# A change to a kernel

A Trainium2 kernel in raw Bass. Each change is traced through the code before it is run; then its result is given, and at the end why.

## The inputs

From the reference program:

~~~python
D_MODEL = 1024
BATCH = 1
SEQ = 512
DEPTH = 1
GLA_HEADS = 4
GLA_QK = D_MODEL // 2
GLA_V = D_MODEL
GLA_DK = GLA_QK // GLA_HEADS
GLA_DV = GLA_V // GLA_HEADS
GLA_LOWRANK = 16
GLA_LOGIT_NORM = 16.0
HGRN_EXPAND = 128
HGRN_HEADS = D_MODEL // HGRN_EXPAND
HGRN_K = D_MODEL
HGRN_V = D_MODEL
HGRN_DV = HGRN_V // HGRN_HEADS
D_FF = ((8 * D_MODEL // 3 + 255) // 256) * 256
CONV_W = 3
CHUNK = 64
EPS = 1e-6
IN_SIZES = (GLA_QK, GLA_QK, GLA_V, GLA_V, GLA_LOWRANK,
            HGRN_K, HGRN_K, HGRN_V, HGRN_V, D_MODEL, D_MODEL)
D_IN = sum(IN_SIZES)
kernel_name = "hybrid_gla_hgrn2_convffn_adaln"
_drawn_inputs = setup_inputs
def setup_inputs(seed: int = 0) -> dict:
    key = jax.random.key(seed)
    ks = jax.random.split(key, 20)
    def nrm(k, shape, scale):
        return jax.random.normal(k, shape, jnp.float32) * scale
    return {
        "x": nrm(ks[0], (BATCH, SEQ, D_MODEL), 1.0),
        "c": nrm(ks[1], (BATCH, D_MODEL), 1.0),
        "w_ada": nrm(ks[2], (DEPTH, D_MODEL, 6 * D_MODEL), 0.5 * D_MODEL ** -0.5),
        "b_ada": nrm(ks[3], (DEPTH, 6 * D_MODEL), 0.02),
        "norm_mix_w": 1.0 + nrm(ks[4], (DEPTH, D_MODEL), 0.02),
        "w_in": nrm(ks[5], (DEPTH, D_MODEL, D_IN), D_MODEL ** -0.5),
        "w_gk2": nrm(ks[6], (DEPTH, GLA_LOWRANK, GLA_QK), GLA_LOWRANK ** -0.5),
        "b_gk2": nrm(ks[7], (DEPTH, GLA_QK), 0.1),
        "gla_norm_w": 1.0 + nrm(ks[8], (DEPTH, GLA_DV), 0.02),
        "hgrn_lb": nrm(ks[9], (DEPTH + 1, HGRN_K), 0.1),
        "hgrn_norm_w": 1.0 + nrm(ks[10], (DEPTH, HGRN_DV), 0.02),
        "w_out": nrm(ks[11], (DEPTH, D_MODEL, D_MODEL), D_MODEL ** -0.5),
        "norm_ffn_w": 1.0 + nrm(ks[12], (DEPTH, D_MODEL), 0.02),
        "w_up": nrm(ks[13], (DEPTH, D_MODEL, 2 * D_FF), D_MODEL ** -0.5),
        "conv_w": nrm(ks[14], (DEPTH, CONV_W, 2 * D_FF), CONV_W ** -0.5),
        "conv_b": nrm(ks[15], (DEPTH, 2 * D_FF), 0.02),
        "w_down": nrm(ks[16], (DEPTH, D_FF, D_MODEL), D_FF ** -0.5),
        "final_norm_w": 1.0 + nrm(ks[17], (D_MODEL,), 0.02),
    }
def setup_inputs(seed=0):
    import zlib
    import numpy as np
    out = dict(_drawn_inputs(seed))
    spreads = {}
    factors = {'b_ada': 2.736,
     'norm_mix_w': 8.0,
     'w_gk2': 2.728,
     'b_gk2': 8.0,
     'gla_norm_w': 27.145,
     'hgrn_lb': 8.0,
     'hgrn_norm_w': 22.985,
     'norm_ffn_w': 22.748,
     'conv_b': 21.99,
     'final_norm_w': 8.503}
    for name, (base, spread) in spreads.items():
        noise = np.random.default_rng([zlib.crc32(name.encode()), seed]).standard_normal(out[name].shape)
        drawn = base * np.exp(spread * noise) if base else spread * noise
        out[name] = __import__('jax').numpy.asarray(drawn.astype(out[name].dtype))
    for name, factor in factors.items():
        out[name] = (out[name] * factor).astype(out[name].dtype)
    return out
~~~

## The kernel

This version passes the check below. Parts that the changes do not touch are left out, as marked.

~~~python
from contextlib import ExitStack
import concourse.bass as bass
from concourse import mybir
F32 = mybir.dt.float32
F32R = mybir.dt.float32r
BF16 = mybir.dt.bfloat16
U32 = mybir.dt.uint32
ALU = mybir.AluOpType
ACT = mybir.ActivationFunctionType
P = 128
D = 1024
T = 512
KT = D // P
# ... lines 14 to 16 left out
GROUPS = 4
# ... lines 18 to 22 left out
LOGIT_NORM = 16.0
# ... lines 24 to 34 left out
S_A, S_HQ, S_B = 8, 12, 14
RING, RAW = 6, 3
AHEAD = 4
PIECES = KT // 2
# ... lines 39 to 55 stand in the diff
EXEC = [(g, n) for g in range(GROUPS) for n in RUNS[g]]
SPLIT_AT = ({1: ((0, 6),), 6: ((0, 7), (1, 2)), 7: ((0, 12), (1, 3)), 12: ((0, 13), (1, 4)), 13: ((1, 0), (1, 1))},
            {0: ((1, 5),), 1: ((1, 6),), 2: ((1, 7),), 6: ((2, 2),), 7: ((1, 12), (2, 3)), 12: ((1, 13), (2, 4)),
             13: ((2, 0), (2, 1))},
# ... lines 60 to 63 left out
SPLITS = [(0, 0), (0, 1)] + [m for g in range(GROUPS) for n in RUNS[g] for m in SPLIT_AT[g].get(n, ())]
FIRST = PIECES + NG
# ... lines 66 to 68 left out
assert U_OUT % RING == 0 and sorted(SPLITS[:-2]) == sorted(EXEC)
# ... lines 70 to 92 left out
P11, PT1, PT2, P22, PT3, P21, PT4 = range(7)
WU = (NP + 1) // 2
# ... lines 95 to 145 left out
def slot_free(g, n):
    u = exec_of(g, n) if g < GROUPS else U_OUT
    if g < GROUPS and quad_of(n) is not None:
# ... lines 149 to 154 left out
    return PIECES + max(j for j in range(NG) if g_slot(j) == w_slot(g, n)) + 1
def act_count(g, n):
    i = EXEC.index((g, n))
    return TT + sum(not S_HQ <= m < S_B for _, m in EXEC[:i + 1])
def dve_count(g, n):
    i = EXEC.index((g, n))
    return sum(m >= S_A for _, m in EXEC[:i + 1])
def g_end(q, p):
    return 2 * G_PASSES.index((q, p)) + 1
# ... lines 164 to 175 stand in the diff
assert len(ADA_AT) == GROUPS * KT
def ada_rows_at(g, n):
    return [r for r, at in enumerate(ADA_AT) if at == (g, n)]
def build(nc, x, c, w_ada, b_ada, norm_mix_w, w_in, w_gk2, b_gk2, gla_norm_w, hgrn_lb, hgrn_norm_w,
          w_out, norm_ffn_w, w_up, conv_w, conv_b, w_down, final_norm_w, out):
    ctx = ExitStack()
    with ctx:
        def sem(name):
            return ctx.enter_context(nc.semaphore(name))
        def sbuf(stack):
            def alloc(name, shape, dt=F32):
                return stack.enter_context(nc.sbuf_tensor(name, shape, dt))
# ... lines 188 to 190 left out
        w_hi = sb("w_hi", [P, RING, KT, P], F32R)
        w_lo = sb("w_lo", [P, RING, KT, P], F32R)
# ... lines 193 to 196 left out
        ident = sb("ident", [P, P])
# ... lines 198 to 238 left out
        sg = sm("sg", [P, 2, T])
# ... lines 240 to 258 left out
        stack = sm("stack", [P, 32])
# ... lines 260 to 266 left out
        g_gate = sg_("g_gate", [P, 2 * TT, 2 * P])
# ... lines 268 to 291 left out
        load_in = [sem(f"load_in{i}") for i in range(TT + PIECES)]
# ... lines 293 to 297 left out
        ada0_in = [sem(f"ada0_in{i}") for i in range(PIECES)]
# ... lines 299 to 320 left out
        lr_done = sem("lr_done")
# ... lines 322 to 326 left out
        stack_made = sem("stack_made")
        ada_folded = sem("ada_folded")
        ada_summed = sem("ada_summed")
        h_full_made = sem("h_full_made")
        h_hi_made = sem("h_hi_made")
        h_lo_made = sem("h_lo_made")
        hi_made = sem("hi_made")
        lo_made = sem("lo_made")
        proj_done = sem("proj_done")
# ... lines 336 to 340 left out
        a_made = sem("a_made")
        t_made = sem("t_made")
        stashed = sem("stashed")
        folded = sem("folded")
        side_sig = sem("side_sig")
        side_weighed = sem("side_weighed")
# ... lines 347 to 370 left out
        sides_made = sem("sides_made")
        gated = sem("gated")
# ... lines 373 to 404 left out
        t_added = [sem(f"t_added{i}") for i in range(WU)]
# ... lines 406 to 444 left out
        def g_dest(x):
            q, p, b = G_TILES[x]
            kind, g = QUADS[2 * q + (p in (GS4, GS3))]
            t = b + 2 * (p in (GS3, GA22))
            return kind, (side_a if kind == "A" else side_b)(g, t)
        def block_at(q, k, i):
            at = G_PLACES[q][k]
            if at == 0:
                return raw[:, i].rearrange("p k c -> p (k c)").rearrange("p (a b) -> p a b", b=T)
            if at == 1:
                return (raw[:, 2] if i == 0 else g_blocks[:, 0].rearrange("p a b -> p (a b)").rearrange("p (k c) -> p k c", c=P)
                        ).rearrange("p k c -> p (k c)").rearrange("p (a b) -> p a b", b=T)
            if at == 2:
                return g_blocks[:, 1 + i]
            return g_blocks[:, 3] if i == 0 else g_block4[:]
        def block_count(q, k, i):
            at = G_PLACES[q][k]
            s_ = 2 * at + i
            return load_in[s_], (16 if s_ < TT else 32) + 32 * (q + 1)
# ... lines 464 to 468 left out
        def flat(ap):
            return ap.rearrange("p a b -> p (a b)")
        def wide_w(ring, j):
            return ring[:, g_slot(j)].rearrange("p k c -> p (k c)")
        def left_full(a):
            k0, t0 = ((0, T // 2), (0, 0), (4, 0), (4, T // 2))[a]
            return h_full[:, k0:k0 + 4, t0:t0 + T // 2]
# ... lines 476 to 520 left out
        def _(sp):
# ... lines 522 to 539 left out
            def load(u, src, free):
                if free is not None:
                    sp.wait_ge(lo_made, free)
                sp.dma_start(raw[:, raw_slot(u)], src).then_inc(raw_in[raw_slot(u)], 16)
            def block_load(q, k, i):
                if q:
                    done = {0: GA22, 1: GS3, 2: GS4, 3: G21}[G_PLACES[q - 1].index(G_PLACES[q][k])]
                    sp.wait_ge(lo_made, PIECES + g_end(q - 1, done) + i)
                for half in range(2):
                    sp.dma_start(block_at(q, k, i)[:, :, half * 2 * P:(half + 1) * 2 * P], block_src(q, k, i, half)
                                 ).then_inc(block_count(q, k, i)[0], 16)
            def block_free(place):
                done = {0: GA22, 1: GS3, 2: GS4, 3: G21}[G_PLACES[PAIRS - 1].index(place)]
                return PIECES + g_end(PAIRS - 1, done) + 1
# ... lines 554 to 558 left out
            def ada_load(r):
                if r >= GROUPS * KT:
# ... lines 561 to 563 left out
                else:
                    sp.wait_ge(side_sig, NT)
                    sp.wait_ge(side_weighed, NT)
                sp.dma_start(ada_w[:, r % 2], wada_v[:, r % KT, (2 + r // KT) * D:(3 + r // KT) * D]
# ... lines 568 to 589 stand in the diff
                unit_load(g, n)
            ada_load(0)
            ada_load(1)
            def group_loads(g):
                for n in RUNS[g]:
                    for m in SPLIT_AT[g].get(n, ()):
# ... lines 596 to 598 left out
                        elif u < U_OUT + 2:
# ... lines 600 to 608 left out
            for j in range(KT):
                if j >= 2:
                    out_load(j)
                if j == 2:
                    sp.wait_ge(o_done, 3 * GROUPS)
                    sp.wait_ge(rn_made, 2 * GROUPS)
# ... lines 615 to 636 left out
            for i in range(WU):
                u = U_DOWN + i
                sp.wait_ge(lo_made, u - RAW + 1)
                sp.dma_start(wide(raw[:, raw_slot(u)], i), down_rows(0, i, left)).then_inc(raw_in[raw_slot(u)], 16)
            for i in (3, 4, 5, 0, 1, 2):
                if i >= 3:
                    sp.wait_ge(prod_made, FT)
                else:
                    sp.wait_ge(lo_made, U_DOWN + WU)
                sp.dma_start(t_three(i), down_rows(1, i, right)).then_inc(r22_in, 16)
            for i in range(WU):
                sp.wait_ge(lo_made, U_DOWN + place(PT3, i) + 1)
# ... lines 649 to 660 left out
        def _(pool):
            pool.memset(ones[:], 1.0).then_inc(const_made, 1)
            pool.memset(ident[:], 0.0).then_inc(const_made, 1)
# ... lines 664 to 667 left out
            def row(dst, src, n):
                pool.dma_start(rows[dst % P:dst % P + n, dst // P, :], src).then_inc(rows_in, 16)
# ... lines 670 to 702 left out
            def gate_mul(x, dest, sig, weighed):
                pool.wait_ge(*sig)
                pool.tensor_tensor(sg[:, x % 2, 0:2 * P], sg[:, x % 2, 0:2 * P], sg[:, x % 2, 2 * P:T], ALU.mult
                                   ).then_inc(sides_made, 1)
# ... lines 707 to 716 stand in the diff
                gate_mul(NT + j, side_a(g, j) if j < TT else side_b(g, j - TT), (taken_act, act_count(g, n)),
                         (taken_dve, dve_count(g, n)))
            def add_block(q, k, i, dst, done):
                for half in range(2):
                    pool.dma_start(dst[:, :, half * 2 * P:(half + 1) * 2 * P], block_src(q, k, i, half), accum_op=ALU.add
                                   ).then_inc(done, 16)
# ... lines 723 to 750 stand in the diff
                    pool.wait_ge(taken_dve, dve_count(g - 1, S_HQ))
                    times_q(g - 1, 1, qry[:, 0])
                    pool.wait_ge(taken_dve, dve_count(g - 1, S_HQ + 1))
                    times_q(g - 1, 2, qry[:, 1])
# ... lines 755 to 759 left out
            g = GROUPS - 1
# ... lines 761 to 784 left out
            def add_rows(dst, k_half, i, cols_, done):
                f0 = k_half * NP + 2 * i
                pool.dma_start(dst, wdown_v[f0:f0 + len(pairs(i)), :, cols_].rearrange("f p n -> p f n"),
                               accum_op=ALU.add).then_inc(done, 16)
# ... lines 789 to 795 left out
            for i in range(WU):
                pool.wait_ge(lo_made, U_DOWN + place(PT1, i) + 1)
                add_rows(t_sum(i), 1, i, right, t_added[i])
            for i in range(WU):
                pool.wait_ge(lo_made, U_DOWN + place(PT2, i) + 1)
                add_rows(t_sum(i), 1, i, left, t_added[i])
            for i in range(WU):
                pool.wait_ge(lo_made, U_DOWN + place(P22, i) + 1)
# ... lines 804 to 807 left out
        def _(act):
            def split_hi(u, count, free):
                act.wait_ge(raw_in[raw_slot(u)], count)
                if free is not None:
                    act.wait_ge(proj_done, free)
                act.activation(w_hi[:, slot(u)].rearrange("p k c -> p (k c)"),
                               raw[:, raw_slot(u)].rearrange("p k c -> p (k c)"), ACT.Copy).then_inc(hi_made, 1)
            def split_hi_g(g, n):
                u = split_of(g, n)
                act.wait_ge(raw_in[raw_slot(u)], 16 * raw_count(u))
                act.wait_ge(proj_done, slot_free(g, n))
                act.activation(w_hi[:, w_slot(g, n)].rearrange("p k c -> p (k c)"),
# ... lines 820 to 829 stand in the diff
                    pass
                elif j < RING:
                    act.wait_ge(proj_done, PIECES)
                else:
                    act.wait_ge(proj_done, PIECES + j - RING + 1)
                act.activation(wide_w(w_hi, j), flat(block_at(q, G_BLOCK[p], i)), ACT.Copy).then_inc(hi_made, 1)
            def comb_high(a):
                act.wait_ge(a_made, a + 1)
                if a == 0:
                    act.wait_ge(ada0_summed, PIECES)
                act.activation(comb_hi[:, a], left_full(a), ACT.Copy, scale=-1.0 if a == 1 else 1.0).then_inc(p_hi_made, 1)
            def stash_product(q, p):
                at = G_STASHED.index(p)
                act.wait_ge(proj_done, PIECES + g_end(q, p) + 1)
                act.wait_ge(p_lo_made, (2, 2, 4)[at])
                act.wait_ge(a_made, 4)
                if q:
                    gone = g_tile(q - 1, (G21, GS3, GS4)[at]) + 2
                    act.wait_ge(side_weighed, gone)
                    act.wait_ge(side_sig, gone)
                for b in range(2):
                    act.activation(stash[:, at, b], ps[:, g_banks(q, p)[b]], ACT.Copy).then_inc(stashed, 1)
            def side_sigmoids(q, p):
                for b in range(2):
                    x = g_tile(q, p) + b
                    if p == GA22:
                        act.wait_ge(side_weighed, x + 1)
                        src = ps[:, g_banks(q, p)[b]]
                    else:
                        act.wait_ge(folded, g_folds(q, p) - 1 + b)
                        src = stash[:, (G21, GS3, GS4).index(p), b]
                    if x >= 2:
                        act.wait_ge(gated, x - 1)
                    else:
                        act.wait_ge(lo_made, PIECES)
                    act.activation(sg[:, x % 2], src, ACT.Sigmoid).then_inc(side_sig, 1)
# ... lines 866 to 874 left out
            def first_hi(i):
                act.wait_ge(w_first_in[i], 32)
                act.activation(w_hi[:, 0:4, 2 * i:2 * i + 2].rearrange("p u k c -> p k u c"),
                               w_first[:, 2 * i:2 * i + 2], ACT.Copy).then_inc(hi_made, 1)
# ... lines 879 to 900 left out
            for k in range(KT):
# ... lines 902 to 905 left out
                act.activation(h_full[:, k], xs[:, k % 2], ACT.Identity, bias=ada[:, k:k + 1]
                               ).then_inc(h_full_made, 1)
# ... lines 908 to 915 left out
            act.wait_ge(lr_done, 1)
            act.activation(lrT[:, :], ps[:, B_MISC], ACT.Copy).then_inc(lr_taken, 1)
            for t in range(TT):
# ... lines 919 to 938 stand in the diff
                if h == 2:
                    act.wait_ge(o_done, g * 3 + 1)
                else:
                    act.wait_ge(o_done, g * 3)
                act.activation(kp[:, s, 0:CARRIED + CHUNK], d_last[:, s, 0:CARRIED + CHUNK], ACT.Exp, scale=-inv).then_inc(exp_made, 1)
                act.activation(decay[:, h], bcum[:, s, CHUNK - 1::CHUNK], ACT.Exp, scale=inv).then_inc(exp_made, 1)
                act.activation(ks[:, s], d_ref[:, s], ACT.Exp, scale=-inv).then_inc(exp_made, 1)
                act.activation(qs[:, s], d_ref[:, s], ACT.Exp, scale=inv).then_inc(exp_made, 1)
                act.activation(qe[:, s, CHUNK:T], bcum[:, s, CHUNK:T], ACT.Exp, scale=inv).then_inc(exp_made, 1)
            def softplus(g):
                act.wait_ge(z_made, g + 1)
                act.activation(lg[:, 1], lg[:, 0], ACT.Abs).then_inc(soft_step, 1)
                act.wait_ge(soft_step, g * 3 + 1)
                act.activation(lg[:, 1], lg[:, 1], ACT.Exp, scale=-1.0).then_inc(soft_step, 1)
                act.wait_ge(soft_step, g * 3 + 2)
                act.activation(lg[:, 1], lg[:, 1], ACT.Ln, bias=one_c).then_inc(soft_step, 1)
# ... lines 955 to 993 left out
            def merged_hi(ks, tok, n):
                act.wait_ge(merged_made, 6)
                act.wait_ge(proj_done, U_OUT - NU + n + 1)
# ... lines 997 to 1002 left out
            def evacuate(g, n):
                act.wait_ge(proj_done, exec_of(g, n) + 1)
# ... lines 1005 to 1026 left out
                else:
                    j = n - S_A if n < S_HQ else n - S_B + TT
                    act.wait_ge(gated, NT + j - 1)
                    act.activation(sg[:, (NT + j) % 2], bank, ACT.Sigmoid).then_inc(taken_act, 1)
            def group(g):
                p, last = g - 1, g == GROUPS - 1
                for n in RUNS[g]:
                    splits = SPLIT_AT[g].get(n, ())
                    if n == S_HQ and not last:
                        split_hi_g(*splits[0])
# ... lines 1037 to 1039 left out
                    if n == 10 and last or n == S_HQ + 1 and not last:
                        if not last:
                            split_hi_g(*SPLIT_AT[g][n][0])
                        exps(g, 1, 1.0)
                    if n == 11 and last or n == S_HQ + 1 and not last:
# ... lines 1045 to 1052 stand in the diff
                        take_kT(p, 2)
                    if g and n == 3:
                        exps(g, 0, 1.0 / LOGIT_NORM)
                    if g and n == 4:
# ... lines 1057 to 1068 left out
                    if not (n == S_HQ + 1 and not last):
                        for m in splits:
                            split_hi_g(*m)
                    if g and n == 2:
                        softplus(g)
                    if last and n == 16:
                        merged_hi(slice(0, 6), slice(0, EARLIER), 15)
                        hgrn_rms(g)
# ... lines 1077 to 1085 stand in the diff
            def split_u(u):
                split_hi(u, 16 * raw_count(u), u - 5)
            split_hi(U_OUT + 2, 16 * raw_count(U_OUT + 2), U_OUT)
            split_hi(U_OUT + 3, 16 * raw_count(U_OUT + 3), U_OUT)
            act.wait_ge(mt_done, GROUPS * TT)
# ... lines 1091 to 1124 left out
            def conv_unit(r, m):
# ... lines 1126 to 1129 left out
                act.wait_ge(proj_done, r * 6 + u + 1)
# ... lines 1131 to 1145 left out
            def left_high(m):
# ... lines 1147 to 1149 left out
                elif p == PT1:
                    act.wait_ge(s1_made, q + 1)
                elif p == PT2:
                    act.wait_ge(s2_made, q + 1)
                elif p == P22:
                    act.wait_ge(s4_made, q + 1)
                elif p == PT3:
                    act.wait_ge(s3_made, q + 1)
                act.wait_ge(proj_done, left_free(m))
                act.activation(left_part(h_hi, m), left_of(p, k0, k1), ACT.Copy).then_inc(p_hi_made, 1)
            def down_hi(j):
                p, i = DOWN[j]
                u = U_DOWN + j
                if p == P11:
# ... lines 1164 to 1170 stand in the diff
                        act.wait_ge(r_added[i % RAW], 16 * (i // RAW + 1))
                    elif p == P22:
                        act.wait_ge(r22_in, 16 * WU)
                    else:
                        act.wait_ge(r21_in[i % RAW], 16 * (i // RAW + 1))
                    src = t_three(i)
                act.wait_ge(proj_done, u - 5)
                act.activation(wide(w_hi[:, slot(u)], i), src, ACT.Copy).then_inc(hi_made, 1)
# ... lines 1179 to 1193 left out
            for m in range(2):
# ... lines 1195 to 1199 left out
                act.wait_ge(proj_done, u + 1)
# ... lines 1201 to 1238 left out
        def _(dve):
            def split_lo(u, count):
                dve.wait_ge(hi_made, count)
                dve.tensor_tensor(w_lo[:, slot(u)].rearrange("p k c -> p (k c)"),
                                  raw[:, raw_slot(u)].rearrange("p k c -> p (k c)"),
                                  w_hi[:, slot(u)].rearrange("p k c -> p (k c)").bitcast(F32),
                                  ALU.subtract).then_inc(lo_made, 1)
# ... lines 1246 to 1253 left out
            def ada0_finish(i):
# ... lines 1255 to 1258 left out
                dve.tensor_tensor(part(ada[:, 0:16]),
                                  ps[:, 3 if i else 1, 0:P].rearrange("p (a b c) -> p a b c", b=2, c=32)[:, :, :, 0],
                                  part(vecs[:, V_BADA:V_BADA + 16]), ALU.add).then_inc(ada0_made, 1)
                dve.wait_ge(ada0_made, 2 * i + 1)
                dve.scalar_tensor_tensor(out=a_mix[:, k0:k0 + 2], in0=ada[:, 8 + k0:10 + k0], scalar=1.0,
                                         in1=vecs[:, V_NMIX + k0:V_NMIX + k0 + 2],
                                         op0=ALU.add, op1=ALU.mult).then_inc(ada0_made, 1)
                dve.wait_ge(ada0_made, 2 * i + 2)
            def x_scaled(k):
                if k >= 2:
                    dve.wait_ge(h_full_made, k - 1)
# ... lines 1270 to 1277 left out
            def first_lo(i):
                dve.wait_ge(hi_made, i + 1)
                part = w_hi[:, 0:4, 2 * i:2 * i + 2].rearrange("p u k c -> p k u c")
                dve.tensor_tensor(w_lo[:, 0:4, 2 * i:2 * i + 2].rearrange("p u k c -> p k u c"),
                                  w_first[:, 2 * i:2 * i + 2], part.bitcast(F32), ALU.subtract).then_inc(lo_made, 1)
# ... lines 1283 to 1287 left out
            def inverses(a, b, count):
                dve.wait_ge(start_act, count)
                dve.tensor_scalar(rst[:, a:b], ssq[:, a:b], 1.0 / D, EPS, ALU.mult, ALU.add).then_inc(start_dve, 1)
# ... lines 1291 to 1327 left out
            dve.tensor_tensor(lbt[:, 1], l0, lbt[:, 0], ALU.subtract).then_inc(start_dve, 1)
            dve.tensor_tensor(lbt[:, 2], l1, lbt[:, 0], ALU.subtract).then_inc(start_dve, 1)
            def block_lo(j):
                q, p, i = G_UNITS[j]
                dve.wait_ge(hi_made, PIECES + j + 1)
                dve.tensor_tensor(wide_w(w_lo, j), flat(block_at(q, G_BLOCK[p], i)), wide_w(w_hi, j).bitcast(F32),
                                  ALU.subtract).then_inc(lo_made, 1)
# ... lines 1335 to 1337 left out
            dve.tensor_tensor(lbt[:, 3], lbt[:, 1], lbt[:, 2], ALU.add).then_inc(start_dve, 1)
# ... lines 1339 to 1343 left out
            dve.tensor_scalar(omlb, lb, -1.0, 1.0, ALU.mult, ALU.add).then_inc(start_dve, 1)
            dve.wait_ge(gk2_in, 4 * 16)
            def decays(g, h, b):
# ... lines 1347 to 1352 left out
                src = lg[:, max(h - 1, 0)]
                dve.tensor_tensor_scan(bcum[:, b], scan_mask[:], src, 0.0, ALU.mult, ALU.add).then_inc(scan_made, 1)
                dve.wait_ge(scan_made, g * 3 + h + 1)
                for dst, at in ((d_last, CHUNK - 1), (d_ref, CHUNK // 2 - 1)):
                    dve.tensor_tensor(dst[:, b].rearrange("p (c t) -> p c t", t=CHUNK), b3,
                                      b3[:, :, at:at + 1].to_broadcast([P, NCH, CHUNK]),
                                      ALU.subtract).then_inc(d_made, 1)
# ... lines 1360 to 1414 left out
            def weigh(g, n):
                dve.wait_ge(taken_act, act_count(g, n))
                src = ps[:, bank_of(g, n), 0:2 * P]
# ... lines 1418 to 1423 left out
            def g_fold(q, p):
                at, bank = (G21, GS3, GS4).index(p), g_banks(q, p)
                dve.wait_ge(proj_done, PIECES + g_end(q, p) + 1)
                dve.wait_ge(stashed, g_stash(q, G_STASHED[at]) + 2)
                for b in range(2):
                    if p == G21:
                        ins = dve.tensor_tensor(stash[:, at, b], ps[:, bank[b]], stash[:, at, b], ALU.add)
                    else:
                        ins = dve.scalar_tensor_tensor(out=stash[:, at, b], in0=stash[:, at, b], scalar=-1.0, in1=ps[:, bank[b]],
                                                       op0=ALU.mult, op1=ALU.subtract)
                    ins.then_inc(folded, 1)
            def g_weigh(q, p):
                for b in range(2):
                    x = g_tile(q, p) + b
                    if p == GA22:
                        dve.wait_ge(proj_done, PIECES + g_end(q, p) + 1)
                        src = ps[:, g_banks(q, p)[b], 0:2 * P]
                    else:
                        dve.wait_ge(folded, g_folds(q, p) - 1 + b)
                        src = stash[:, (G21, GS3, GS4).index(p), b, 0:2 * P]
                    kind, dest = g_dest(x)
                    weighed_side(dest, kind, src).then_inc(side_weighed, 1)
            def g_out(q, p):
# ... lines 1447 to 1462 stand in the diff
                    dve.scalar_tensor_tensor(out=comb_lo[:, a], in0=left_full(a), scalar=-1.0, in1=comb_hi[:, a].bitcast(F32),
                                             op0=ALU.mult, op1=ALU.subtract).then_inc(p_lo_made, 1)
                else:
                    dve.tensor_tensor(comb_lo[:, a], left_full(a), comb_hi[:, a].bitcast(F32), ALU.subtract
                                      ).then_inc(p_lo_made, 1)
            def gla_y(g, t):
                dve.wait_ge(rn_made, g * 2 + 1)
                dve.wait_ge(gated, NT + t + 1 if g == GROUPS - 1 else NT)
                dve.scalar_tensor_tensor(out=side_a(g, t), in0=o_of(0, t), scalar=rn[:, t:t + 1], in1=side_a(g, t),
                                         op0=ALU.mult, op1=ALU.mult).then_inc(y_made, 1)
            def hgrn_y(g, t):
                dve.wait_ge(rn_made, g * 2 + 2)
                dve.wait_ge(gated, NT + TT + t + 1 if g == GROUPS - 1 else NT)
# ... lines 1476 to 1480 left out
            def ada_row_of(r):
# ... lines 1482 to 1491 left out
                if m == KT - 1:
                    dve.wait_ge(ada_used, r + 1)
                    dve.tensor_reduce(ada_t[:, g], ada_acc[:].rearrange("p (b j) -> p b j", j=32),
                                      mybir.AxisListType.X, ALU.add, apply_transpose=True).then_inc(ada_folded, 1)
            def gla_z(g):
                dve.wait_ge(z_done, g + 1)
                dve.tensor_scalar(lg[:, 0], ps[:, MISC_Z], vecs[:, bass.ds(g + V_BGK, 1)], None, ALU.add
                                  ).then_inc(z_made, 1)
            def gla_decays(g):
                dve.wait_ge(soft_step, g * 3 + 3)
                dve.scalar_tensor_tensor(out=lg[:, 0], in0=lg[:, 0], scalar=0.0, in1=lg[:, 1],
                                         op0=ALU.min, op1=ALU.subtract).then_inc(la_made, 1)
                dve.wait_ge(la_made, g + 1)
                decays(g, 0, 0)
            def merged_lo(ks, tok, count):
                dve.wait_ge(m_hi_made, count)
                dve.tensor_tensor(h_lo[:, ks, tok], merged[:, ks, tok], h_hi[:, ks, tok].bitcast(F32), ALU.subtract
                                  ).then_inc(m_lo_made, 1)
            def split_lo_g(g, n):
                u = split_of(g, n)
                dve.wait_ge(hi_made, u + 1)
                dve.tensor_tensor(w_lo[:, w_slot(g, n)].rearrange("p k c -> p (k c)"),
                                  raw[:, raw_slot(u)].rearrange("p k c -> p (k c)"),
                                  w_hi[:, w_slot(g, n)].rearrange("p k c -> p (k c)").bitcast(F32),
                                  ALU.subtract).then_inc(lo_made, 1)
            def next_gk2(g):
                if g:
                    dve.wait_ge(z_done, g)
# ... lines 1520 to 1557 stand in the diff
                    if g and n == 2:
                        states(p, 1)
                        states(p, 2)
                        mask_scores(p, 1)
# ... lines 1562 to 1574 left out
                        states(g, 0)
                    if late:
                        split_lo_g(*SPLIT_AT[g][n][0])
                        if g == 0:
# ... lines 1579 to 1584 stand in the diff
                        for m in SPLIT_AT[g].get(n, ()):
                            split_lo_g(*m)
                    if g and n == 4 or g == 0 and n == 6:
                        dve.wait_ge(taken_act, act_count(g, 1))
# ... lines 1589 to 1608 left out
                    if S_HQ <= n < S_B:
                        silu(g, n - S_HQ)
                    elif n >= S_A:
                        weigh(g, n)
# ... lines 1613 to 1622 stand in the diff
            hgrn_y(GROUPS - 1, TT - 1)
            split_lo(U_OUT + 2, U_OUT + 3)
            split_lo(U_OUT + 3, U_OUT + 4)
            for k in (6, 7):
                dve.wait_ge(m_hi_made, k - 1)
                dve.tensor_tensor(h_lo[:, k], ps[:, B_STATE + k - 6], h_hi[:, k].bitcast(F32), ALU.subtract
                                  ).then_inc(m_lo_made, 1)
            dve.wait_ge(ada_summed, 1)
            dve.tensor_tensor(ada[:, 16:48], ps[:, B_O, 0:32], vecs[:, V_BADA + 16:V_BADA + 48], ALU.add
# ... lines 1632 to 1635 left out
            dve.scalar_tensor_tensor(out=a_ffn, in0=ada[:, 32:40], scalar=1.0, in1=vecs[:, V_NFFN:V_NFFN + 8],
                                     op0=ALU.add, op1=ALU.mult).then_inc(a_ffn_made, 1)
# ... lines 1638 to 1642 left out
            def squares_sum(j):
# ... lines 1644 to 1646 left out
                dve.tensor_tensor(rn2[:], rn2[:], n_tmp[:, (j - 1) % 2], ALU.add).then_inc(sq2_summed, 1)
            for j in range(KT):
# ... lines 1649 to 1658 left out
                dve.wait_ge(proj_done, U_OUT + max(j, 1) + 1)
# ... lines 1660 to 1684 left out
            def taps(r, m, b, end):
                ch = r * 3 + (m // 2) + (m % 2) * FT if end is None else end + (m % 2) * FT
                dve.wait_ge(conv_a, r * 6 + b + 1)
                dve.scalar_tensor_tensor(out=conv[:, m, 1:T], in0=ps[:, m, 0:T - 1],
                                         scalar=vecs[:, bass.ds(ch + V_TAP1, 1)], in1=conv[:, m, 1:T],
                                         op0=ALU.mult, op1=ALU.add).then_inc(conv_b_, 1)
                dve.wait_ge(conv_b_, r * 6 + b + 1)
                dve.scalar_tensor_tensor(out=conv[:, m, 2:T], in0=ps[:, m, 0:T - 2],
                                         scalar=vecs[:, bass.ds(ch + V_TAP0, 1)], in1=conv[:, m, 2:T],
                                         op0=ALU.mult, op1=ALU.add).then_inc(conv_made, 1)
# ... lines 1695 to 1708 left out
            def down_lo(j):
                p, i = DOWN[j]
                u = U_DOWN + j
                src = wide(raw[:, raw_slot(u)], i) if p == P11 else t_sum(i) if p in (PT1, PT2, PT4) else t_three(i)
                dve.wait_ge(hi_made, u + 1)
                dve.tensor_tensor(wide(w_lo[:, slot(u)], i), src, wide(w_hi[:, slot(u)], i).bitcast(F32), ALU.subtract
                                  ).then_inc(lo_made, 1)
# ... lines 1716 to 1720 left out
            def s2(q):
                k0, k1 = A_RANGES[q]
                dve.wait_ge(p_lo_made, LEFT0 + A_OF[PT1, q] + 1)
                dve.scalar_tensor_tensor(out=left_of(PT2, k0, k1), in0=left_of(PT2, k0, k1), scalar=-1.0,
                                         in1=left_of(P11, k0, k1), op0=ALU.mult, op1=ALU.subtract).then_inc(s2_made, 1)
            def s4(q):
# ... lines 1727 to 1730 left out
                dve.scalar_tensor_tensor(out=left_of(P22, k0, k1), in0=left_of(P21, k0, k1), scalar=-1.0,
                                         in1=left_of(PT2, k0, k1), op0=ALU.mult, op1=ALU.subtract).then_inc(s4_made, 1)
            def s3(q):
                k0, k1 = A_RANGES[q]
                dve.wait_ge(s4_made, q + 1)
                dve.wait_ge(p_lo_made, LEFT0 + A_OF[PT2, q] + 1)
                dve.scalar_tensor_tensor(out=left_of(PT3, k0, k1), in0=left_of(PT3, k0, k1), scalar=-1.0,
                                         in1=left_of(PT4, k0, k1), op0=ALU.mult, op1=ALU.subtract).then_inc(s3_made, 1)
# ... lines 1739 to 1750 left out
            def fold(n):
                p, i, half, plus = FOLDS[n]
                dve.wait_ge(proj_done, U_DOWN + place(p, WU - 1) + 1)
# ... lines 1754 to 2240 left out
~~~

## The check

Each version is built for the chip and then run in the instruction-level simulator with its race detector on. The run must end, and the outputs must be finite and agree with the reference within bounds. A version can fail by a data race, a semaphore race, a deadlock, NaN or inf, wrong values, a read of memory that it has not written, or a refusal by the build. The simulator fills memory that was never written with NaN and refuses most reads of bytes that still belong to an earlier tile.

## Change 1, to the kernel above

~~~diff
--- before.py
+++ after.py
@@ -39,17 +39,17 @@
 QUADS = [("A", 0), ("A", 1), ("A", 2), ("B", 0), ("B", 1), ("B", 2)]
 PAIRS = len(QUADS) // 2
 G11, GS1, GS2, GS4, GS3, G21, GA22 = range(7)
-G_PASSES = ([(0, p) for p in (G11, G21, GS1, GS2, GS4, GS3)] + [(1, G11), (0, GA22)]
-            + [(1, p) for p in (GS1, GS2, GS4, GS3, G21, GA22)]
-            + [(2, p) for p in (G11, GS1, GS2, GS4, GS3, G21, GA22)])
+G_PASSES = ([(0, G11), (0, G21), (1, G11)] + [(0, p) for p in (GS1, GS2, GS4, GS3)] + [(1, G21), (0, GA22)]
+            + [(1, p) for p in (GS1, GS2, GS4, GS3)] + [(2, G11), (1, GA22)]
+            + [(2, p) for p in (GS1, GS2, GS4, GS3, G21, GA22)])
 G_UNITS = [(q, p, i) for q, p in G_PASSES for i in range(2)]
 NG = len(G_UNITS)
 G_TILES = [(q, p, b) for q, p in G_PASSES if p in (GS4, GS3, G21, GA22) for b in range(2)]
 NT = len(G_TILES)
 G_STASHED = (G11, GS1, GS2)
-G_SUMS = {GS1: (0, 1), GS2: (0, 2)}
 G_BLOCK = {G11: 0, GS1: 0, GS2: 0, GA22: 0, GS3: 1, GS4: 2, G21: 3}
-G_PLACES = ((0, 2, 3, 1), (1, 3, 2, 0), (2, 3, 0, 1))
+G_PLACES = ((0, 2, 3, 1), (1, 2, 0, 3), (3, 2, 0, 1))
+G_ORDER = ((0, 3, 2, 1), (0, 3, 1, 2), (0, 2, 1, 3))
 G_X, G_Y, G_Z = ((6, 7), (4, 5), (6, 7)), (0, 1), (2, 3)
 LEFT0 = 4
 RUNS = ((0, 1, 6, 7, 12, 13), tuple(range(8)) + (12, 13), tuple(range(8)) + (12, 13), tuple(range(NU)))
@@ -164,12 +164,18 @@
 def g_tile(q, p):
     return G_TILES.index((q, p, 0))
 def g_stash(q, p):
-    return 6 * q + 2 * G_STASHED.index(p)
+    return 2 * [at for at in G_PASSES if at[1] in G_STASHED].index((q, p))
 def g_folds(q, p):
     return sum(pp != GA22 for _, pp, _ in G_TILES[:g_tile(q, p)]) + 2
-def g_added(q):
-    return 32 * (q + 1)
-G_END = {g_end(q, p): (q, p) for q, p in G_PASSES}
+def g_added(q, p):
+    return 32 * (q + 1) if p == GS3 else 64 * q + (32 if p == GS1 else 64)
+G_OUTS = (GS4, GS3, G21, GA22)
+STASH_AT = {g_end(q, p) + RING + {(0, G11): 1, (1, G11): 3}.get((q, p), 0): (q, p) for q, p in G_PASSES if p in G_STASHED}
+FOLD_STEP = {g_end(q, p) + RING + {(0, G21): 2}.get((q, p), 0): (q, p) for q, p in G_PASSES if p in G_OUTS}
+SIG_STEP = {j + 1: at for j, at in FOLD_STEP.items()}
+GATE_STEP = {j + 3: at for j, at in FOLD_STEP.items()}
+COMB_STEP = {4: 0, 6: 1, 8: 2, 10: 3}
+assert len(STASH_AT) == 3 * PAIRS and len(FOLD_STEP) == 4 * PAIRS
 ADA_STEPS = {0: (7, 7, 12, 13), 1: (1, 2, 3, 3, 4, 4, 5, 6), 2: (1, 2, 3, 3, 4, 4, 5, 6),
              3: (1, 2, 3, 3, 4, 4, 5, 6, 8, 9, 10, 11)}
 ADA_AT = [(g, n) for g in range(GROUPS) for n in ADA_STEPS[g]]
@@ -568,22 +574,24 @@
                              ).then_inc(ada_in[r % 2], 16)
             sp.wait_ge(x_turned, 2 * TT)
             sp.wait_ge(start_act, 8)
-            for k in (0, 3):
+            for k in G_ORDER[0][:2]:
                 for i in range(2):
                     block_load(0, k, i)
             sp.wait_ge(hi_made, PIECES)
-            for k in (1, 2):
+            for k in G_ORDER[0][2:]:
                 for i in range(2):
                     if k == 2 and i == 1:
                         sp.wait_ge(lo_made, PIECES)
                     block_load(0, k, i)
             sp.dma_start(gnw_b[:], gla_norm_w.to_broadcast([P, 2 * P])).then_inc(nw_in, 16)
             sp.dma_start(hnw_b[:], hgrn_norm_w.to_broadcast([P, P])).then_inc(nw_in, 16)
+            for i in range(2):
+                block_load(1, 0, i)
             sp.wait_ge(xT_made_act, 2)
             sp.wait_ge(xT_made_dve, X_DVE)
             sp.dma_start(xT_dram, xT[:]).then_inc(xT_out, 16)
             for q in range(1, PAIRS):
-                for k in (0, 1, 2, 3):
+                for k in G_ORDER[q][2 - q:]:
                     for i in range(2):
                         block_load(q, k, i)
             for g, n in SPLITS[:RAW]:
@@ -707,10 +715,6 @@
                 pool.wait_ge(*weighed)
                 pool.wait_ge(sides_made, x + 1)
                 pool.tensor_tensor(dest, dest, sg[:, x % 2, 0:2 * P], ALU.mult).then_inc(gated, 1)
-            def g_gates(q, p):
-                for b in range(2):
-                    x = g_tile(q, p) + b
-                    gate_mul(x, g_dest(x)[1], (side_sig, x + 1), (side_weighed, x + 1))
             def last_gate(j):
                 n = S_A + j if j < TT else S_B + j - TT
                 g = GROUPS - 1
@@ -723,28 +727,17 @@
             def both(g, t):
                 pool.wait_ge(y_made, g * 3 * TT + TT + 2 * t + 2)
                 pool.tensor_tensor(side_a(g, t), side_a(g, t), side_b(g, t), ALU.add).then_inc(summed, 1)
-            pool.wait_ge(h_full_made, KT)
-            pool.wait_ge(lr_done, 1)
-            pool.tensor_tensor(left_full(0), left_full(3), left_full(0), ALU.subtract).then_inc(a_made, 1)
-            pool.wait_ge(a_made, 1)
-            pool.tensor_tensor(left_full(1), left_full(0), left_full(1), ALU.add).then_inc(a_made, 1)
-            pool.wait_ge(a_made, 2)
-            pool.tensor_tensor(left_full(2), left_full(1), left_full(2), ALU.subtract).then_inc(a_made, 1)
-            pool.tensor_tensor(left_full(3), left_full(1), left_full(3), ALU.subtract).then_inc(a_made, 1)
             for j in range(NG):
-                if j - RING in G_END and G_END[j - RING][1] in (GS4, GS3, G21, GA22):
-                    g_gates(*G_END[j - RING])
-                if j + 2 < NG and G_UNITS[j + 2][1] == GS1:
-                    q, p, i = G_UNITS[j + 2]
-                    pool.wait_ge(t_made, 4 * q + i + 1)
+                q, p, i = G_UNITS[j]
+                if p == G11:
+                    pool.wait_ge(lo_made, PIECES + j + 1)
+                    add_block(q, 1, i, block_at(q, 0, i), t_added[2 + i])
+                    pool.wait_ge(*block_count(q, 1, i))
                     add_block(q, 2, i, block_at(q, 1, i), t_added[i])
-                q, p, i = G_UNITS[j]
                 if p == GS2:
                     pool.wait_ge(lo_made, PIECES + j + 1)
                     add_block(q, 3, i, block_at(q, 0, i), t_added[2 + i])
-            for p in (GS3, G21, GA22):
-                g_gates(PAIRS - 1, p)
-            pool.wait_ge(proj_done, PIECES + NG)
+            pool.wait_ge(proj_done, PIECES + g_end(PAIRS - 1, GS4) + 1)
             pool.memset(sT[:], 0.0).then_inc(mask_made, 1)
             for g in range(GROUPS):
                 if g:
@@ -820,10 +813,10 @@
                                raw[:, raw_slot(u)].rearrange("p k c -> p (k c)"), ACT.Copy).then_inc(hi_made, 1)
             def block_hi(j):
                 q, p, i = G_UNITS[j]
-                if p in G_SUMS:
-                    act.wait_ge(t_made, 4 * q + 2 * (p == GS2) + i + 1)
-                elif p in (GS3, GA22):
-                    act.wait_ge(t_added[i if p == GS3 else 2 + i], g_added(q))
+                if p == GS2:
+                    act.wait_ge(t_made, 2 * q + i + 1)
+                elif p in (GS1, GS3, GA22):
+                    act.wait_ge(t_added[i if p == GS3 else 2 + i], g_added(q, p))
                 else:
                     act.wait_ge(*block_count(q, G_BLOCK[p], i))
                 if j < 2:
@@ -919,20 +912,13 @@
                 act.wait_ge(proj_done, t + 1)
                 act.activation(v[:, t], ps[:, V_BANKS[t]], ACT.Copy).then_inc(taken_act, 1)
             for j in range(2, NG):
-                if j - RING in G_END and G_END[j - RING][1] in G_STASHED:
-                    stash_product(*G_END[j - RING])
-                q, p, i = G_UNITS[j]
-                if q == 0 and i == 0 and p in (GS1, GS2, GS4, GS3):
-                    comb_high((GS1, GS2, GS4, GS3).index(p))
+                if j in STASH_AT:
+                    stash_product(*STASH_AT[j])
+                if j in COMB_STEP:
+                    comb_high(COMB_STEP[j])
                 block_hi(j)
-                if j - RING - 1 in G_END and G_END[j - RING - 1][1] in (GS4, GS3, G21, GA22):
-                    side_sigmoids(*G_END[j - RING - 1])
-            split_hi_g(0, 0)
-            side_sigmoids(PAIRS - 1, GS4)
-            split_hi_g(0, 1)
-            side_sigmoids(PAIRS - 1, GS3)
-            side_sigmoids(PAIRS - 1, G21)
-            side_sigmoids(PAIRS - 1, GA22)
+                if j in SIG_STEP:
+                    side_sigmoids(*SIG_STEP[j])
             def exps(g, h, inv):
                 s = h % 2
                 act.wait_ge(d_made, g * 6 + 2 * h + 2)
@@ -1045,8 +1031,6 @@
                         exps(g, 2, 1.0)
                         if not last:
                             split_hi_g(*SPLIT_AT[g][n][1])
-                    if g == 0 and n == 6:
-                        exps(g, 0, 1.0 / LOGIT_NORM)
                     if g and n == 0:
                         gla_rms(p)
                         take_kT(p, 1)
@@ -1077,9 +1061,16 @@
                     if last and n == 17:
                         merged_hi(slice(0, 6), slice(EARLIER, EARLY), 16)
                         merged_hi(slice(0, 2), slice(EARLY, T), 17)
+                    if g == 0 and n == 1:
+                        exps(g, 0, 1.0 / LOGIT_NORM)
                     evacuate(g, n)
-                    if g == 0 and n == 0:
-                        softplus(g)
+            side_sigmoids(PAIRS - 1, GS4)
+            split_hi_g(0, 0)
+            split_hi_g(0, 1)
+            side_sigmoids(PAIRS - 1, GS3)
+            side_sigmoids(PAIRS - 1, G21)
+            softplus(0)
+            side_sigmoids(PAIRS - 1, GA22)
             for g in range(GROUPS):
                 group(g)
             merged_hi(slice(2, 6), slice(EARLY, T), 17)
@@ -1164,7 +1155,7 @@
                     act.wait_ge(raw_in[raw_slot(u)], 16 * raw_count(u))
                     src = wide(raw[:, raw_slot(u)], i)
                 elif p in (PT1, PT2, PT4):
-                    act.wait_ge(t_added[i], {PT1: 16, PT2: 32, PT4: 48}[p] + (g_added(PAIRS - 1) if i < 4 else 0))
+                    act.wait_ge(t_added[i], {PT1: 16, PT2: 32, PT4: 48}[p] + (g_added(PAIRS - 1, GS3 if i < 2 else GA22) if i < 4 else 0))
                     src = t_sum(i)
                 else:
                     if p == PT3:
@@ -1447,16 +1438,29 @@
                 if p != GA22:
                     g_fold(q, p)
                 g_weigh(q, p)
+            def g_gate(q, p):
+                for b in range(2):
+                    x = g_tile(q, p) + b
+                    dve.wait_ge(side_sig, x + 1)
+                    dve.tensor_tensor(sg[:, x % 2, 0:2 * P], sg[:, x % 2, 0:2 * P], sg[:, x % 2, 2 * P:T], ALU.mult
+                                      ).then_inc(sides_made, 1)
+                for b in range(2):
+                    x = g_tile(q, p) + b
+                    dest = g_dest(x)[1]
+                    dve.wait_ge(side_weighed, x + 1)
+                    dve.wait_ge(sides_made, x + 1)
+                    dve.tensor_tensor(dest, dest, sg[:, x % 2, 0:2 * P], ALU.mult).then_inc(gated, 1)
             def g_sum(j):
                 q, p, i = G_UNITS[j]
-                a, b = G_SUMS[p]
-                if p == GS1:
-                    dve.wait_ge(lo_made, PIECES + 2 * G_PASSES.index((q, G11)) + i + 1)
-                else:
-                    dve.wait_ge(lo_made, PIECES + 2 * G_PASSES.index((q, GS1)) + i + 1)
-                dve.wait_ge(*block_count(q, b, i))
-                dve.tensor_tensor(flat(block_at(q, a, i)), flat(block_at(q, a, i)), flat(block_at(q, b, i)), ALU.add
+                dve.wait_ge(lo_made, PIECES + 2 * G_PASSES.index((q, GS1)) + i + 1)
+                dve.wait_ge(*block_count(q, 2, i))
+                dve.tensor_tensor(flat(block_at(q, 0, i)), flat(block_at(q, 0, i)), flat(block_at(q, 2, i)), ALU.add
                                   ).then_inc(t_made, 1)
+            def left_sum(a):
+                src, op = ((3, ALU.subtract), (0, ALU.add), (1, ALU.subtract), (1, ALU.subtract))[a]
+                if a in (1, 2):
+                    dve.wait_ge(a_made, a)
+                dve.tensor_tensor(left_full(a), left_full(src), left_full(a), op).then_inc(a_made, 1)
             def comb_low(a):
                 dve.wait_ge(p_hi_made, a + 1)
                 if a == 1:
@@ -1520,38 +1524,47 @@
                 dve.tensor_copy(gk2_g[:], gk2[:, g * P:(g + 1) * P]).then_inc(gk2_made, 1)
             next_gk2(0)
             for j in range(2, NG):
-                if j - RING in G_END and G_END[j - RING][1] in (GS4, GS3, G21, GA22):
-                    if j - RING == min(g_end(0, p) for p in (GS4, GS3, G21)):
+                if j in FOLD_STEP:
+                    if j == min(FOLD_STEP):
                         dve.wait_ge(nw_in, 32)
                         for w_b in (gnw_b, hnw_b):
                             dve.tensor_scalar(w_b[:], w_b[:], qscale, None, ALU.mult).then_inc(nw_made, 1)
                         dve.wait_ge(nw_made, 2)
                         dve.wait_ge(xT_out, 16)
-                    g_out(*G_END[j - RING])
-                q, p, i = G_UNITS[j]
-                if q == 0 and i == 0 and p in (GS1, GS2, GS4, GS3):
-                    comb_low((GS1, GS2, GS4, GS3).index(p))
+                    g_out(*FOLD_STEP[j])
+                if j in COMB_STEP:
+                    comb_low(COMB_STEP[j])
                 block_lo(j)
-                if j + 2 < NG and G_UNITS[j + 2][1] in G_SUMS:
+                if j == 2:
+                    dve.wait_ge(h_full_made, KT)
+                    dve.wait_ge(lr_done, 1)
+                if j + 2 in COMB_STEP:
+                    left_sum(COMB_STEP[j + 2])
+                if j + 2 < NG and G_UNITS[j + 2][1] == GS2:
                     g_sum(j + 2)
-            split_lo_g(0, 0)
-            g_out(PAIRS - 1, GS3)
-            split_lo_g(0, 1)
-            g_out(PAIRS - 1, G21)
-            g_out(PAIRS - 1, GA22)
+                if j in GATE_STEP:
+                    g_gate(*GATE_STEP[j])
+            for j in range(NG, NG + RING + 3):
+                if j in FOLD_STEP:
+                    g_out(*FOLD_STEP[j])
+                if j in GATE_STEP:
+                    g_gate(*GATE_STEP[j])
+                if j == NG:
+                    split_lo_g(0, 0)
+                if j == NG + 2:
+                    split_lo_g(0, 1)
+                if j == max(FOLD_STEP) - 1:
+                    gla_z(0)
             dve.wait_ge(mask_made, 5)
-            dve.wait_ge(side_sig, NT)
-            dve.tensor_reduce(stack[:], ident[:].rearrange("p (b j) -> p j b", j=32),
-                              mybir.AxisListType.X, ALU.add).then_inc(stack_made, 1)
             def group(g):
                 p, last = g - 1, g == GROUPS - 1
                 for n in RUNS[g]:
                     late = n == S_HQ + 1 and not last
                     if g == 0 and n == 0:
-                        gla_z(0)
                         next_gk2(1)
-                    if g == 0 and n == 1:
                         gla_decays(0)
+                        dve.tensor_reduce(stack[:], ident[:].rearrange("p (b j) -> p j b", j=32),
+                                          mybir.AxisListType.X, ALU.add).then_inc(stack_made, 1)
                     if g and n == 1:
                         for t in range(TT):
                             gla_y(p, t)
@@ -1579,6 +1592,7 @@
                             states(g, 0)
                         decays(g, 2, 0)
                         times_k(g, 1)
+                        gla_z(g + 1)
                         times_k(g, 2)
                         split_lo_g(*SPLIT_AT[g][n][1])
                     else:
@@ -1613,10 +1627,8 @@
                     if n == 16:
                         for t in range(TT - 1):
                             hgrn_y(g, t)
-                    if late:
-                        gla_z(g + 1)
-                        if g + 2 < GROUPS:
-                            next_gk2(g + 2)
+                    if late and g + 2 < GROUPS:
+                        next_gk2(g + 2)
             for g in range(GROUPS):
                 group(g)
             merged_lo(slice(2, 6), slice(EARLY, T), 4)
~~~

### Trace

1. Hunks in order.
- Constants: `G_PASSES` moves `(1, G11)` to index 2, `(1, G21)` to 7 and `(2, G11)` to 13. `G_PLACES` changes, `G_ORDER` is new and `G_SUMS` goes.
- Helpers: `g_stash` counts by pass order, `g_added` takes `p`, and the tables `STASH_AT`, `FOLD_STEP`, `SIG_STEP`, `GATE_STEP` and `COMB_STEP` are new.
- sp: block loads follow `G_ORDER`, and `block_load(1, 0, i)` moves ahead of the `xT_dram` store.
- pool: `g_gates` and the four `a_made` subtractions and additions leave. Adds into blocks 0 and 1 are issued at G11 units, on `t_added[2 + i]` and `t_added[i]`. The `sT` memset waits for (2, GS4).
- act: `block_hi` waits, the stash/comb/sigmoid schedule, `exps`, `softplus(0)` and the `t_added` base of `down_hi` change.
- dve: `g_gate`, `left_sum`, the `g_sum` change, a new loop and tail, and moves of `gla_z`, `gla_decays` and the `stack` reduce.

2. Pass ends with the new order. `g_end` is `2 * index + 1`: (0,G11)=1, (0,G21)=3, (1,G11)=5, (0,GS1)=7, (0,GS2)=9, (0,GS4)=11, (0,GS3)=13, (1,G21)=15, (0,GA22)=17, (1,GS1)=19, (1,GS2)=21, (1,GS4)=23, (1,GS3)=25, (2,G11)=27, (1,GA22)=29, (2,GS1)=31, (2,GS2)=33, (2,GS4)=35, (2,GS3)=37, (2,G21)=39, (2,GA22)=41. NG=42 and RING=6. `STASH_AT` holds 8, 14, 13, 15, 25, 27, 33, 37, 39: nine distinct keys. `FOLD_STEP` holds 11, 17, 19, 21, 23, 29, 31, 35, 41, 43, 45, 47: twelve keys. The assert holds.

3. Early loads. `block_load(1, 0, i)` has place 1, and pair 0 used place 1 for k=3, so `done` is G21. The wait is `lo_made >= PIECES + 3 + i`, which units 2 and 3 supply. Those units need `block_count(0, 3, i)`, loaded second in `G_ORDER[0]`. Nothing there needs sp to pass first, so this load does not block.

4. Does the stash order agree with `g_stash`? It numbers (0,G11)=0, (1,G11)=2, (0,GS1)=4, (0,GS2)=6. Act runs step 13, which is (0,GS1), before step 14, which is (1,G11). The fold of (1,G21) at DVE step 21 therefore waits only for 4. However, the fold of (0,GS4) at step 17 already waited for 8, and by then (1,G11) at step 14 is counted. The swap is absorbed on that engine.

5. `a_made` now. The producer is `left_sum`, on DVE, called by `if j + 2 in COMB_STEP: left_sum(COMB_STEP[j + 2])` after `block_lo(j)`. With `COMB_STEP = {4: 0, 6: 1, 8: 2, 10: 3}` the calls are at j=2 (a=0), j=4 (a=1), j=6 (a=2) and j=8 (a=3). Each increments `a_made` by one, so the value is 3 after j=6 and reaches 4 only after `block_lo(8)`.

6. Who waits for 4? `stash_product` keeps `act.wait_ge(a_made, 4)` for every p and q. The first stash is (0,G11): 1 + 6 + 1 = 8. Act at j=8 therefore runs `if j in STASH_AT: stash_product(*STASH_AT[j])` first, then `comb_high(2)`, then `block_hi(8)`. Can `a_made` become 4 while act stands there?

7. DVE by hand, trips 2 to 8.
- j=2: `block_lo(2)` waits `hi_made >= PIECES + 3`; then `h_full_made`, `lr_done`, `left_sum(0)`, giving `a_made` 1.
- j=4: `comb_low(0)` needs `p_hi_made` 1, which act gives at its step 4 after `a_made` 1; `block_lo(4)`; `left_sum(1)` gives 2.
- j=6: `comb_low(1)`, `block_lo(6)`, `left_sum(2)` gives 3.
- j=7: `block_lo(7)` waits `hi_made >= PIECES + 8`, which act gave at its step 7.
- j=8: `comb_low(2)` waits `p_hi_made >= 3`, which comes from act's `comb_high(2)` at its step 8, after the stash. Even past that, `block_lo(8)` waits `PIECES + 9`, from act's `block_hi(8)`, also after the stash.

8. The circle closes. Act at step 8 waits for the fourth `a_made`. DVE at step 8 waits for the third `p_hi_made`, and then the ninth block of `hi_made`, before it issues `left_sum(3)`. Act holds both behind that wait. At this point `hi_made` stands at `PIECES + 8`, from four `first_hi` and units 0 to 7. The old supplier, the pool's four operations before its loop, depended on neither act's step 8 nor DVE's; the diff deletes it. No other printed line increments `a_made`. Each engine takes its stream in order (the Trainium skill's overview page gives each engine its own instruction stream, synchronized only through semaphores), so neither wait can be bypassed. PE, pool and sp then run dry behind act and DVE.

9. `t_added[2 + i]`, beyond or near that point. Pool issues adds at units 0 and 1 (32 each), at units 4 and 5 for (1,G11) (to 64), and at units 8 and 9 for (0,GS2) (to 96). `g_added(0, GA22)` is 64, and `g_added(1, GS1)` is 96. So (0,GA22) at units 16 and 17 would be let through by (1,G11)'s adds while (0,GS2)'s adds may be outstanding. That is a second fault, but act never reaches unit 16.

10. The same semaphore at unit 6. Act waits `t_added[2] >= 32`. Pool may issue unit 4's adds after `lo_made >= PIECES + 5`, with no wait on unit 0's adds. The Trainium skill's DMA page says two DMAs in flight sharing a semaphore can fill each other's count. That mixture is possible before the hang, so it could be reported as a semaphore race. It depends on how the queue's completions are ordered by the detector, whereas the circle of step 8 holds on every schedule.

11. Pool's wait at unit 4 on `block_count(1, 1, 0)`: the load needs `lo_made` past GS3's units of pair 0, which rest on pool's unit 0 and 1 adds only. There is no circle here.

12. `g_gate` on DVE multiplies SBUF operands `sg` and a side tile, legal for that engine; `sides_made` and `gated` keep their counts, two per pass. The ordering of `side_sigmoids` at j+1 against gates at j+3 reads sensibly: tile x waits `gated >= x - 1`. No earlier failure is met there.

13. Weighing. The certain fault is the wait for `a_made` 4 at act step 8 against `left_sum(3)` at the end of DVE step 8. The possible rival is the shared count on `t_added[2]` from step 10, with the wrong count for GA22 lying beyond the hang. The forecast is that the run stops with act and DVE waiting on each other.

Verdict before the run: it deadlocks (chance of passing: 3 in 100).

### Result

The version failed with a semaphore race.

~~~text
SemaphoreRace: Activation (I-923) waits for semaphore $231 t_added2 >= 32, which can be met by Pool (I-478) (incremented it to 16), Pool (I-479) (incremented it to 32) and also by Pool (I-490) (incremented it to 48), Pool (I-491) (incremented it to 64): on hardware the wait may pass after either.
~~~

## Trying a fix

Step 10: `t_added2` reaches 32 through unit 0's adds (I-478, I-479), but unit 4's (I-490, I-491) may fill the count for unit 6's wait. Step 9's wrong `g_added` counts share this semaphore. Step 8's certain circle lies behind: `left_sum(3)` must precede act's step 8.

~~~diff
--- before.py
+++ after.py
@@ -168,6 +168,6 @@
 def g_folds(q, p):
     return sum(pp != GA22 for _, pp, _ in G_TILES[:g_tile(q, p)]) + 2
-def g_added(q, p):
-    return 32 * (q + 1) if p == GS3 else 64 * q + (32 if p == GS1 else 64)
+def g_added(q):
+    return 32 * (q + 1)
 G_OUTS = (GS4, GS3, G21, GA22)
 STASH_AT = {g_end(q, p) + RING + {(0, G11): 1, (1, G11): 3}.get((q, p), 0): (q, p) for q, p in G_PASSES if p in G_STASHED}
@@ -732,5 +732,7 @@
                 if p == G11:
                     pool.wait_ge(lo_made, PIECES + j + 1)
-                    add_block(q, 1, i, block_at(q, 0, i), t_added[2 + i])
+                    if q:
+                        pool.wait_ge(t_added[4 + i], g_added(q - 1))
+                    add_block(q, 1, i, block_at(q, 0, i), t_added[4 + i])
                     pool.wait_ge(*block_count(q, 1, i))
                     add_block(q, 2, i, block_at(q, 1, i), t_added[i])
@@ -817,5 +819,5 @@
                     act.wait_ge(t_made, 2 * q + i + 1)
                 elif p in (GS1, GS3, GA22):
-                    act.wait_ge(t_added[i if p == GS3 else 2 + i], g_added(q, p))
+                    act.wait_ge(t_added[{GS3: 0, GA22: 2, GS1: 4}[p] + i], g_added(q))
                 else:
                     act.wait_ge(*block_count(q, G_BLOCK[p], i))
@@ -1156,5 +1158,5 @@
                     src = wide(raw[:, raw_slot(u)], i)
                 elif p in (PT1, PT2, PT4):
-                    act.wait_ge(t_added[i], {PT1: 16, PT2: 32, PT4: 48}[p] + (g_added(PAIRS - 1, GS3 if i < 2 else GA22) if i < 4 else 0))
+                    act.wait_ge(t_added[i], {PT1: 16, PT2: 32, PT4: 48}[p] + g_added(PAIRS - 1))
                     src = t_sum(i)
                 else:
@@ -1539,6 +1541,6 @@
                     dve.wait_ge(h_full_made, KT)
                     dve.wait_ge(lr_done, 1)
-                if j + 2 in COMB_STEP:
-                    left_sum(COMB_STEP[j + 2])
+                if j < 6:
+                    left_sum(j - 2)
                 if j + 2 < NG and G_UNITS[j + 2][1] == GS2:
                     g_sum(j + 2)
~~~

GS1's adds get `t_added[4 + i]`, and each later pair waits for the earlier pair's full count before adding, so no increment is ambiguous. GA22 keeps `t_added[2 + i]` alone; every semaphore ends at 96, the new base of `down_hi`. `left_sum` now brings `a_made` to 4 at DVE step 5, before act's step 8. The risks are six semaphores being assumed, and left-out PE waits on `stashed` that may count in pass order. Chance of passing: 66 in 100.

The patched version passed the check.

The run confirms that the reported race is gone and that the patched version finishes; it was not run on a chip. The patch cures the fault and keeps the pass order. It gives up the overlap of unit 4's adds with unit 0's. For `q == 2` the new wait is redundant: unit 26's `lo_made` wait already follows act's wait at unit 18. No run tested the `left_sum` hunk alone, and six `t_added` semaphores was a guess until this run passed.

## Why change 1 failed

A wait for a count is safe from an uncounted increment that is ordered after the wait, or after the increments that the wait counted; unit 4's adds had neither order. Before the change `t_added[2 + i]` carried only GS2's adds during the passes of `G_PASSES`, and the next pair's followed act's wait at the previous GA22 through `lo_made`.

A chip could be harmed: the Trainium skill's DMA page says two in-flight DMAs sharing a semaphore can satisfy a wait before the first has landed, as observed on trn2. Act could split a block before its sum was complete.

The trace in hindsight. Step 10 found this fault but ranked it too low, saying it "depends on how the queue's completions are ordered by the detector". Nothing orders the completions of adds that may be spread over several DMA engines. The checker objects to missing order, so no unlucky schedule is needed. Step 13 also ignored position: act's wait is at unit 6, before the stash at step 8.

The circle of steps 5 to 8 stands on the printed lines, but no run showed it: the first stopped at the race, and the patched version already has the fourth left sum at DVE step 5.

Step 9's miscount stands and was not run by itself; the patched version has only GS2's adds on `t_added[2 + i]` during the passes of `G_PASSES`, so it is gone.

Step 11 missed a use of its own fact. Unit 4's wait on `block_count(1, 1, 0)` holds pool until pair 0's GS3, so unit 5's add on `t_added[3]` comes after act's wait at unit 7. The wait at unit 7 is therefore safe from that add.

To carry over. When the DMAs of several rounds share a counting semaphore, check for each wait that every increment it does not count is ordered after the wait or after the increments that it counts; a missing order there is a failure in itself, and the earlier wait in the stream is met first.
